# A change to a kernel

A Trainium2 kernel in Tile. Each change is traced through the code before it is run; then its result is given, and at the end why.

## The inputs

From the reference program:

~~~python
D_MODEL = 1024
BATCH = 1
SEQ = 512
DEPTH = 2
DEC_BATCH = 8
DEC_SEQ = 1
PAST_LEN = 1024
PAGE_SIZE = 128
N_MIXERS = 2
N_ATTN_LAYERS = (DEPTH + 1) // 2
N_SSM_LAYERS = DEPTH // 2
ATTN_GROUPS = ((128, 1), (512, 4), (2048, 16))
N_ATTN_GROUPS = len(ATTN_GROUPS)
ATTN_HEADS = 16
HEAD_DIM = D_MODEL // ATTN_HEADS
ATTN_WIDTH = ATTN_HEADS * HEAD_DIM
ATTN_IN_WIDTH = N_ATTN_GROUPS * 3 * ATTN_WIDTH
ROPE_THETA = 10000.0
SCALE = HEAD_DIM ** -0.5
D_INNER = 2 * D_MODEL
SSM_HEAD_DIM = 64
SSM_HEADS = D_INNER // SSM_HEAD_DIM
SSM_GROUPS = 8
HEADS_PER_GROUP = SSM_HEADS // SSM_GROUPS
D_STATE = 128
CONV_K = 4
CONV_DIM = D_INNER + 2 * SSM_GROUPS * D_STATE
SSM_IN_WIDTH = D_INNER + CONV_DIM + SSM_HEADS
SSD_CHUNK = 128
D_FF = 4 * D_MODEL
ALPHA = (2 * DEPTH) ** 0.25
BETA = (8 * DEPTH) ** -0.25
LN_EPS = 1e-5
RMS_EPS = 1e-5
kernel_name = 'hybrid_dilated_attn_ssd_decoder_step'
F32 = jnp.float32
~~~

The reference program's inputs, by name, type and shape:

~~~text
x_prompt: float32 [1, 512, 1024]
x_sample: float32 [8, 1, 1024]
cache_kv_w128: float32 [1, 8, 128, 2, 16, 64]
cache_kv_w512: float32 [1, 8, 512, 2, 16, 64]
cache_kv_w2048: float32 [1, 8, 1024, 2, 16, 64]
state_ssm: float32 [1, 8, 32, 64, 128]
state_conv: float32 [1, 8, 3, 4096]
attn_w_in: float32 [1, 1024, 9216]
attn_w_out: float32 [1, 1024, 1024]
ssm_w_in: float32 [1, 1024, 6176]
ssm_conv_w: float32 [1, 4, 4096]
ssm_conv_b: float32 [1, 4096]
ssm_dt_bias: float32 [1, 32]
ssm_a_log: float32 [1, 32]
ssm_d: float32 [1, 32]
ssm_norm_w: float32 [1, 2048]
ssm_w_out: float32 [1, 2048, 1024]
mlp_w1: float32 [2, 1024, 4096]
mlp_w2: float32 [2, 4096, 1024]
ln_mix_g: float32 [2, 1024]
ln_mix_b: float32 [2, 1024]
ln_ffn_g: float32 [2, 1024]
ln_ffn_b: float32 [2, 1024]
~~~

## The kernel

This version passes the check below. Parts that the changes do not touch are left out, as marked.

~~~python
import math
from contextlib import ExitStack
import concourse.bass as bass
import concourse.tile as tile
from concourse import mybir
from concourse._compat import with_exitstack
F32 = mybir.dt.float32
F32R = mybir.dt.float32r
I32 = mybir.dt.int32
AF = mybir.ActivationFunctionType
ALU = mybir.AluOpType
AX = mybir.AxisListType
PSUM = bass.MemoryType.PSUM
DRAM = bass.MemoryType.DRAM
P = 128
D = 1024
KD = D // P
SEQ = 512
NB = 8
NT = SEQ + NB
HALF = NT // 2
PAST = 1024
NH = 16
E = 64
SCALE = E ** -0.5
ALPHA = 4 ** 0.25
EPS = 1e-5
NEG = -1.0e30
C_ID, C_U, C_M0, C_M2, C_SEL, C_HM, C_COS, C_SIN, C_END = 0, 128, 256, 512, 640, 768, 770, 770 + NT, 770 + 2 * NT
NDB, NSB, NVB = 3, 3, 2
NU = 46
UW = 2 * NT
WRAW = 4
def cols(part):
    return part if isinstance(part, slice) else slice(part * HALF, (part + 1) * HALF)
class Lane:
    def __init__(self):
        self.todo = []
        self.cur = None
    def add(self, gen):
        self.todo.append(gen)
    def step(self, first):
        if self.cur is None:
            if first or not self.todo:
                return
            self.cur = self.todo.pop(0)
        try:
            next(self.cur)
        except StopIteration:
            self.cur = None
    @property
    def busy(self):
        return self.cur is not None or bool(self.todo)
class Slice:
    def __init__(self, srcs, kind="std", shape=None, uses=2):
        self.srcs, self.kind, self.shape, self.uses = srcs, kind, shape or (KD, P), uses
        self.raw, self.out = [], []
        self.loaded = self.done = self.last_use = None
class Net:
    def __init__(self, ctx, tc, ins, outs):
        self.ctx, self.tc, self.nc = ctx, tc, tc.nc
        self.I, self.O = ins, outs
        pool = lambda **kw: ctx.enter_context(tc.tile_pool(bufs=1, **kw))
# ... lines 64 to 81 left out
    def unit(self, name, dtype=F32):
        return self.up.tile([P, UW], dtype, name=name, tag="U", bufs=NU)
    def pair(self, name, dtype=F32):
        t = self.unit(name, dtype)
        return t[:, 0:NT], t[:, NT:UW]
    def lane(self, name):
        return self.lanes.setdefault(name, Lane())
    def after(self, n, fn):
        self.n_timers += 1
        self.timers.append((self.now + n, self.n_timers, fn))
    def run_lanes(self, timers):
        if timers:
            due = sorted(t for t in self.timers if t[0] <= self.now)
            self.timers = [t for t in self.timers if t[0] > self.now]
            for _, _, fn in due:
                fn()
        for lane in list(self.lanes.values()):
            lane.step(timers)
    def slot(self, work, evac):
        out = work() if work else None
        self.run_lanes(True)
        self.feed()
        if evac:
            evac(out)
        self.run_lanes(False)
        self.now += 1
    @property
    def pending(self):
        return bool(self.timers) or any(x.busy for x in self.lanes.values())
    def drain(self):
        while self.pending:
            self.slot(None, None)
    def feed(self, first=False):
        if self.half_split:
            self.split_lo()
        if self.n_split < len(self.slices):
# ... lines 118 to 120 left out
            used = sum(len(x.out) for x in self.w_live)
            if s.loaded is not None and (s.loaded < self.now or first) and used + need <= self.wbuf:
                self.split_hi(s)
                self.w_live.append(s)
                self.n_split += 1
        while self.n_load < len(self.slices):
            s = self.slices[self.n_load]
            self.raw_live = [x for x in self.raw_live if x.done is None or x.done >= self.now and not first]
            if sum(len(x.srcs) for x in self.raw_live) + len(s.srcs) > WRAW:
                break
            for src in s.srcs:
                t = self.unit("wraw")[:, 0:D]
                self.nc.sync.dma_start(out=t.rearrange("p (a b) -> p a b", a=s.shape[0]), in_=src)
                s.raw.append(t)
            s.loaded = self.now
            self.raw_live.append(s)
            self.n_load += 1
            if self.n_load > 8 and self.n_load % self.copy_every == 0:
                self.copy_some(1)
    def split_hi(self, s):
        nc = self.nc
        for _ in range(2 if s.kind == "qk" else 1):
            s.out.append((self.unit("whi", F32R)[:, 0:D], self.unit("wlo", F32R)[:, 0:D]))
        todo = []
        if s.kind == "qk":
            for ab in range(2):
                hi, lo = s.out[ab]
                for i, raw in enumerate(s.raw):
                    src = raw.rearrange("p (k h a e) -> p k h a e", k=KD, h=2, a=2)[:, :, :, ab, :]
                    dh = hi.rearrange("p (k i h e) -> p k i h e", k=KD, i=2, h=2)[:, :, i]
                    dl = lo.rearrange("p (k i h e) -> p k i h e", k=KD, i=2, h=2)[:, :, i]
                    nc.scalar.activation(out=dh, in_=src, func=AF.Copy)
                    todo.append((dl, src, dh))
        else:
            hi, lo = s.out[0]
            nc.scalar.activation(out=hi, in_=s.raw[0], func=AF.Copy)
            todo.append((lo, s.raw[0], hi))
        self.half_split = (s, todo)
    def split_lo(self):
        s, todo = self.half_split
        for lo, src, hi in todo:
            self.nc.vector.tensor_tensor(out=lo, in0=src, in1=hi.bitcast(F32), op=ALU.subtract)
        s.done = self.now
        self.half_split = None
    def weights(self, s, i=0, m=0, width=P):
        while s.done is None:
            self.feed(True)
        s.last_use = self.now
        s.uses -= 1
        hi, lo = s.out[i]
        return [(hi[:, at:at + P], lo[:, at:at + P]) for at in range(m * P, D, width)]
    def plan_copies(self):
        for src, dst, first, n in (
            (self.I["cache_kv_w2048"], self.O[9], 0, PAST),
            (self.I["cache_kv_w512"], self.O[8], 1, 511),
            (self.I["cache_kv_w128"], self.O[7], 1, 127),
        ):
            s = src[0].rearrange("b t k h e -> b t (k h e)")
            d = dst[0].rearrange("b t k h e -> b t (k h e)")
            step = 128
            for b in range(NB):
# ... lines 182 to 185 left out
    def copy_some(self, n):
        for _ in range(n):
            if self.copies:
                d, s = self.copies.pop()
                self.nc.sync.dma_start(out=d, in_=s)
    def split(self, hi, lo, src):
        self.nc.scalar.activation(out=hi, in_=src, func=AF.Copy)
        self.nc.vector.tensor_tensor(out=lo, in0=src, in1=hi.bitcast(F32), op=ALU.subtract)
    def bank(self, tag, name, bufs):
        return self.ps.tile([P, 512], F32, name=name, tag=tag, bufs=bufs)
    def dense(self, w, x, half):
        cs = cols(half)
        tag = self.dense_banks[self.n_dense % len(self.dense_banks)]
        self.n_dense += 1
        out = self.bank(tag, "psd", NDB if tag == "D" else NVB)[:, 0:cs.stop - cs.start]
        n = 0
        for (wh, wl), (xh, xl) in zip(w, x):
            for a, b in ((wh, xh), (wh, xl), (wl, xh)):
                self.nc.tensor.matmul(out, a, b[:, cs], start=n == 0, stop=n == 3 * len(w) - 1)
                n += 1
        return out
    def evac(self, out, in_):
        self.evac_turn += 1
        if self.evac_turn % 2:
            self.nc.scalar.activation(out=out, in_=in_, func=AF.Copy)
        else:
            self.nc.vector.tensor_copy(out, in_)
    def setup(self):
        nc = self.nc
        self.cb = self.cp.tile([P, C_COS], F32, name="cb")
        trig = self.unit("trig")
        self.ident = self.cb[:, C_ID:C_ID + P]
        self.upper = self.cb[:, C_U:C_U + P]
        self.m0 = self.cb[:, C_M0:C_M0 + 256]
        self.m2 = self.cb[:, C_M2:C_M2 + P]
        self.cossin = trig.rearrange("p (a t) -> p a t", a=2)
        self.sel = self.cb[0:2, C_SEL:C_SEL + P]
        self.hmask = self.cb[:, C_HM:C_HM + 2]
        nc.sync.dma_start(out=self.ident, in_=self.I["consts"][:, C_ID:C_ID + P])
        self.trig = trig
        self.ones_d = self.cp.tile([P, P], F32, name="ones_d")
        nc.vector.memset(self.ones_d, 1.0 / D)
        self.ones1 = self.cp.tile([P, 1], F32, name="ones1")
        nc.vector.memset(self.ones1, 1.0)
        self.mhalf = self.cp.tile([P, 8], F32, name="mhalf")
        nc.vector.memset(self.mhalf, -0.5)
        self.lng = self.cp.tile([P, 8, KD], F32, name="lng")
    def norm_params(self):
        nc = self.nc
        t = self.unit("lnrows")[0:8, 0:D]
        for i, nm in enumerate(("ln_mix_g", "ln_mix_b", "ln_ffn_g", "ln_ffn_b")):
            nc.sync.dma_start(out=t[2 * i:2 * i + 2], in_=self.I[nm])
        for _ in range(6):
            yield
        b = self.bank("S", "lnT", NSB)
        for k in range(KD):
            nc.tensor.transpose(b[:, k * 8:(k + 1) * 8], t[:, k * P:(k + 1) * P], self.ident[0:8, 0:8])
        yield
        nc.vector.tensor_copy(self.lng, b[:, 0:64].rearrange("p (k r) -> p r k", k=KD))
        yield
    def load_x(self):
        nc = self.nc
        x = [self.pair("x", F32R) for _ in range(KD)]
        toks = [self.unit("xtok")[:, 0:D] for _ in range(4)]
        ts = self.unit("xtoks")[0:NB, 0:D]
        def load(i):
            nc.sync.dma_start(out=toks[i], in_=self.I["x_prompt"][0, i * P:(i + 1) * P, :])
        for i in range(3):
            load(i)
        self.feed(True)
        load(3)
        nc.sync.dma_start(out=ts, in_=self.I["x_sample"].rearrange("b o d -> (b o) d"))
# ... lines 258 to 266 left out
        def rest():
            for kk in range(0, KD, 4):
                b = self.bank("S", "xT", NSB)
                for k in range(4):
                    nc.tensor.transpose(b[:, k * P:(k + 1) * P], toks[3][:, (kk + k) * P:(kk + k + 1) * P], self.ident)
                for k in range(4):
                    self.split(x[kk + k][0][:, c:SEQ], x[kk + k][1][:, c:SEQ], b[:, k * P:(k + 1) * P])
            b = self.bank("S", "xTs", NSB)
            for k in range(KD):
                nc.tensor.transpose(b[:, k * NB:(k + 1) * NB], ts[:, k * P:(k + 1) * P], self.ident[0:NB, 0:NB])
            for k in range(KD):
                self.split(x[k][0][:, SEQ:NT], x[k][1][:, SEQ:NT], b[:, k * NB:(k + 1) * NB])
        self.after(0, rest)
        return x
    def token_sums(self, bank, at, src, ones, n):
        for i in range(0, n, P):
            t0 = min(i, n - P)
            self.nc.tensor.matmul(bank[:, at + i // P:at + i // P + 1], src[:, t0:t0 + P], ones, start=True, stop=True)
    def rstd(self, name, bank, at, n):
        nb = -(-n // P)
        v = self.sp.tile([P, 2, 5], F32, name=name, tag=name, bufs=2)
        self.nc.scalar.activation(out=v[:, 0, 0:nb], in_=bank[:, at:at + nb], func=AF.Copy)
        self.nc.gpsimd.tensor_tensor(out=v[:, 1, 0:nb], in0=v[:, 0, 0:nb], in1=self.mhalf[:, 0:nb], op=ALU.pow)
        return v[:, 1]
    def to_rows(self, bank, v, i, t0, n):
        self.nc.tensor.matmul(bank[:, t0:t0 + n], v[:, i:i + 1].broadcast_to((P, P)), self.ident[:, P - n:P], start=True, stop=True)
    def norm(self, acc, total, x, which, layer, half):
        nc = self.nc
        cs = slice(half * HALF, (half + 1) * HALF)
        bank = self.bank("S", "ln", NSB)
        row = bank[:, 0:HALF]
        yield
        nc.tensor.matmul(row, self.ones_d, total, start=True, stop=True)
# ... lines 300 to 310 left out
        for _ in range(3):
# ... lines 312 to 315 left out
        for _ in range(3 if which == layer == half == 0 else 1):
# ... lines 317 to 351 left out
    def attn_layer(self, plan):
# ... lines 353 to 360 left out
        def part(k):
            parts[k] = self.pair("opart", F32R)
            self.split(parts[k][0], parts[k][1], o[k])
        def residual(m):
            if m % 2 == 0:
                acc.extend(self.pair("acc"))
            nc.vector.tensor_tensor(out=acc[m], in0=x[m][0].bitcast(F32), in1=x[m][1].bitcast(F32), op=ALU.add)
# ... lines 368 to 386 left out
        self.copy_every = 2
        def out_slot(ks, m, half, evac):
            def work():
                w = []
                for i in ks:
                    w += self.weights(sl_out[i][m // 4], m=m % 4, width=512)
                return self.dense(w, [parts[k] for i in ks for k in (2 * i, 2 * i + 1)], half)
            self.slot(work, evac)
# ... lines 395 to 406 left out
    def add_to(self, acc, m, half, alpha=None, total=None):
        nc = self.nc
        cs = cols(half)
        def f(ps):
            a = acc[m][:, cs]
            if alpha:
                nc.vector.scalar_tensor_tensor(out=a, in0=a, scalar=alpha, in1=ps, op0=ALU.mult, op1=ALU.add)
            else:
                nc.vector.tensor_tensor(out=a, in0=a, in1=ps, op=ALU.add)
            if total is not None:
                if m == 1:
                    nc.vector.tensor_tensor(out=total, in0=acc[0][:, cs], in1=a, op=ALU.add)
                elif m > 1:
                    nc.vector.tensor_tensor(out=total, in0=total, in1=a, op=ALU.add)
        return f
    def finish_sublayer(self, last, acc, which, layer):
        x = [self.pair("x", F32R) for _ in range(KD)]
        self.dense_banks = "DDDVV"
        tot = self.unit("ln_tot")
        self.wbuf = max(self.wbuf, 10)
        for half in range(2):
            total = tot[:, half * HALF:(half + 1) * HALF]
            for m in range(KD):
                last(m, half, self.add_to(acc, m, half, total=total))
            self.lane("N").add(self.norm(acc, total, x, which, layer, half))
        return x
    def mlp_plan(self, layer):
        w1 = self.I["mlp_w1"][layer].rearrange("(k p) (q m f) -> p k q m f", p=P, q=4, m=KD)
        w2 = self.I["mlp_w2"][layer].rearrange("(q k p) (m f) -> p q k m f", p=P, q=4, m=KD)
        sl1, sl2 = [], []
        for q in range(4):
            sl1.append([Slice([w1[:, :, q, m]]) for m in range(KD)])
            sl2.append([Slice([w2[:, q, :, m]]) for m in range(KD)])
            self.slices += sl1[-1] + sl2[-1]
        return sl1, sl2
    def mlp(self, plan, x, acc):
# ... lines 443 to 446 left out
        for q in range(4):
            h = [self.pair("hid", F32R) for _ in range(KD)]
            def hidden(m, half):
                cs = slice(half * HALF, (half + 1) * HALF)
                def f(ps):
                    t = self.unit("relu")[:, 0:2 * HALF].rearrange("p (i t) -> p i t", i=2)
                    nc.scalar.activation(out=t[:, 0], in_=ps, func=AF.Relu)
                    nc.scalar.activation(out=t[:, 1], in_=t[:, 0], func=AF.Square)
                    def hi():
                        nc.scalar.activation(out=h[m][0][:, cs], in_=t[:, 1], func=AF.Copy)
                    def lo():
                        nc.vector.tensor_tensor(out=h[m][1][:, cs], in0=t[:, 1], in1=h[m][0][:, cs].bitcast(F32), op=ALU.subtract)
                    if q == 3 and m == KD - 1 and half:
                        hi()
                        lo()
                    else:
                        self.after(1, hi)
                        self.after(1 if m == KD - 1 else 2, lo)
                return f
            order = [(m, half) for half in range(2) for m in range(KD)] if q == 0 else [(m, half) for m in range(KD) for half in range(2)]
# ... lines 467 to 474 left out
    def project_qk(self, g, x, cur, sqk):
        nc = self.nc
        F1, F2 = self.pair("F")
        if g != 1:
            cur["K2"] = list(self.pair("K"))
        K = cur["K2"].pop(0)
        cur["F1"][g], cur["F2"][g] = F1, K
        m = {}
        def rope_a(half):
            def f(p1):
                c0 = half * HALF
                m[half] = self.unit("ropem").rearrange("p (i t) -> p i t", i=4)
                nc.vector.tensor_tensor(out=m[half][:, 0:2], in0=p1.unsqueeze(1).broadcast_to((P, 2, HALF)),
                                        in1=self.cossin[:, :, c0:c0 + HALF], op=ALU.mult)
            return f
        def rope_b(half):
            def f(p2):
                c0 = half * HALF
                cs = slice(c0, c0 + HALF)
                t = m[half]
                nc.vector.tensor_tensor(out=t[:, 2:4], in0=p2.unsqueeze(1).broadcast_to((P, 2, HALF)),
                                        in1=self.cossin[:, :, cs], op=ALU.mult)
                nc.vector.tensor_tensor(out=F1[:, cs], in0=t[:, 0], in1=t[:, 3], op=ALU.subtract)
                nc.vector.tensor_tensor(out=F2[:, cs], in0=t[:, 2], in1=t[:, 1], op=ALU.add)
                if half:
                    self.after(1, gather)
                    self.after(2, heads)
            return f
        def gather():
            lo, hi = slice(0, 64), slice(64, P)
            nc.scalar.activation(out=K[lo], in_=F1[hi], func=AF.Copy)
            nc.scalar.activation(out=K[hi], in_=F2[hi], func=AF.Copy)
            nc.scalar.activation(out=F1[hi], in_=F2[lo], func=AF.Copy)
        def heads():
            kz = self.unit("Kz")[:, 0:2 * SEQ].rearrange("p (h t) -> p h t", h=2)
            src = K[:, 0:SEQ] if g == 0 else K[:, 0:SEQ].rearrange("p (m r) -> p r m", r=4)
            for h in range(2):
                dst = kz[:, h] if g == 0 else kz[:, h].rearrange("p (r m) -> p r m", r=4)
                nc.scalar.activation(out=dst, in_=src, func=AF.Copy, scale=self.hmask[:, h:h + 1])
            cur["Kz"][g] = kz
        for half in range(2):
            self.slot(lambda: self.dense(self.weights(sqk, 0), x, half), rope_a(half))
            self.slot(lambda: self.dense(self.weights(sqk, 1), x, half), rope_b(half))
    def project_v(self, g, x, cur, sv):
        if g != 1:
            cur["V2"] = list(self.pair("V"))
        V = cur["V"][g] = cur["V2"].pop(0)
        def keep_v(half):
            def f(pv):
                self.nc.scalar.activation(out=V[:, half * HALF:(half + 1) * HALF], in_=pv, func=AF.Copy)
            return f
        for half in range(2):
            self.slot(lambda: self.dense(self.weights(sv), x, half), keep_v(half))
    def blocks(self, t, g):
        if g == 0:
            return [t[:, i * P:(i + 1) * P] for i in range(4)]
        return [t[:, r:SEQ:4] for r in range(4)]
    NK = (P, P, 67)
    CACHE = (("cache_kv_w128", 1, P), ("cache_kv_w512", 4, P), ("cache_kv_w2048", 16, 64))
    def load_cache(self, c, g, kv, cur):
        nm, step, n = self.CACHE[g]
        src = self.I[nm][0].rearrange("b t k (c h) e -> t b k c (h e)", h=2)
        src = src[0:(n - 1) * step + 1:step, :, :, c, :]
        t = self.unit("cache")[:, 0:D].rearrange("p (b f) -> p b f", b=NB)
        self.nc.sync.dma_start(out=t[0:n], in_=src[:, :, kv, :])
        cur["cv" if kv else "ck"][g] = t
    def new_rows(self, c, g, cur, bank, at, ts):
        nc = self.nc
        n = len(ts)
        rows = self.sp.tile([NB, 3, P], F32, name="newrows", tag="newrows", bufs=2)[:, 0:n]
        nc.scalar.activation(out=rows, in_=bank[0:NB, 0:n * P].rearrange("p (t f) -> p t f", t=n), func=AF.Copy)
        ks = self.O[7 + g][0].rearrange("b t k (c h) e -> b t k c (h e)", h=2)
        def store():
            nc.sync.dma_start(out=cur["scr"][at:at + n, g].rearrange("t b f -> b t f"), in_=rows)
            i = max(at, 1)
            nc.sync.dma_start(out=ks[:, ks.shape[1] - 1, i - 1:at + n - 1, c, :], in_=rows[:, i - at:])
            cur["stored"].add((g, at + n))
        self.after(1, store)
    def attn_values(self, c, g, cur, late=True):
        nc = self.nc
        V = cur["V"][g]
        vb = self.blocks(V, g)
        if g != 1:
            cur["Vt2"] = list(self.pair("Vt"))
        Vt = cur["Vt2"].pop(0)[:, 0:SEQ].rearrange("p (i f) -> p i f", i=4)
        out = self.O[2 + g][0, 0].rearrange("t k (c h) e -> t k c (h e)", h=2)[:, :, c, :]
        b = self.bank("S", "vT", NSB)
        for i in range(4):
            nc.tensor.transpose(b[:, i * P:(i + 1) * P], vb[i], self.ident)
        if late:
            bn = self.bank("S", "nT", NSB)
            nc.tensor.transpose(bn[0:NB, 0:P], V[:, SEQ:NT], self.ident)
        yield
        nc.scalar.activation(out=Vt.rearrange("p i f -> p (i f)"), in_=b, func=AF.Copy)
        cur["Vt"][g] = Vt
        if late:
            self.new_rows(c, g, cur, bn, 2, [V])
        def store():
            if g == 0:
                nc.sync.dma_start(out=out[:, 1, :], in_=Vt[:, 3, :])
            else:
                nc.sync.dma_start(out=out.rearrange("(m r) k f -> m r k f", r=4)[:, :, 1, :], in_=Vt)
        self.after(1, store)
        yield
    def attn_scores(self, c, g, cur, o, late):
        nc = self.nc
        F1, F2 = cur["F1"][g], cur["F2"][g]
        kb = self.blocks(F2, g)
        out = self.O[2 + g][0, 0].rearrange("t k (c h) e -> t k c (h e)", h=2)[:, :, c, :]
        self.load_cache(c, g, 0, cur)
        if not late:
            yield from self.attn_values(c, g, cur, False)
        if late:
            yield
            yield
        bk = self.bank("S", "kT", NSB)
        natural = lambda t: t.rearrange("p (h a e) -> p a h e", h=2, a=2)
        ident = self.ident.rearrange("p (a h e) -> p a h e", a=2, h=2)
        for i in ((3,) if g == 0 else range(4)):
            nc.tensor.transpose(natural(bk[:, i * P:(i + 1) * P]), kb[i], ident)
        ts = [F1, F2] if late else [F1, F2, cur["V"][g]]
        bn = self.bank("S", "nT", NSB)
        for i, t in enumerate(ts):
            row = bn[0:NB, i * P:(i + 1) * P]
            if i < 2:
                nc.tensor.transpose(natural(row), t[:, SEQ:NT], ident)
            else:
                nc.tensor.transpose(row, t[:, SEQ:NT], self.ident)
        yield
        if g == 0:
            cur["scr"] = self.dp.tile([3, 3, NB, P], F32, name="newscr", tag="newscr", bufs=2)
            cur["ss"] = self.sp.tile([P, 3, 16], F32, name="ss", tag="ss", bufs=2)
            cur["st"] = self.sp.tile([P, 2, 4, 2, 3, 2], F32, name="st", tag="st", bufs=2)
        scr, ss = cur["scr"], cur["ss"]
        self.new_rows(c, g, cur, bn, 0, ts)
        if g != 1:
            cur["Kt2"] = list(self.pair("Kt"))
        Kt = cur["Kt2"].pop(0)[:, 0:SEQ].rearrange("p (i f) -> p i f", i=4)
        if g == 0:
            nc.vector.tensor_copy(Kt[:, 3, :], bk[:, 3 * P:4 * P])
        else:
            nc.vector.tensor_copy(Kt.rearrange("p i f -> p (i f)"), bk)
        def store():
            if g == 0:
                nc.sync.dma_start(out=out[:, 0, :], in_=Kt[:, 3, :])
            else:
                nc.sync.dma_start(out=out.rearrange("(m r) k f -> m r k f", r=4)[:, :, 0, :], in_=Kt)
        nk = self.NK[g]
        old = 64 if g == 2 else P
        def spread():
            if g == 2:
                nc.sync.dma_start(out=cur["ck"][2][64:nk], in_=scr[1])
            cur["qb"] = self.unit("qb")[:, 0:D].rearrange("p (b f) -> p b f", b=NB)
            nc.sync.dma_start(out=cur["qb"][0:old], in_=scr[0, g].unsqueeze(0).broadcast_to((old, NB, P)))
            if g == 2:
                nc.sync.dma_start(out=cur["qb"][64:nk], in_=scr[0])
        def prod():
            q = cur["qb"]
            nc.vector.tensor_tensor(out=q[0:nk], in0=q[0:nk], in1=cur["ck"][g][0:nk], op=ALU.mult)
            cur["qp", g] = q
        def total():
            nc.vector.tensor_reduce(out=ss[0:nk, g, :], in_=cur["qp", g][0:nk].rearrange("p b (h e) -> p (b h) e", h=2), axis=AX.X, op=ALU.add)
        self.after(1, store)
        self.after(3, spread)
        self.after(5, prod)
        self.after(6, total)
        if g == 2:
            for i, d in ((0, 4), (1, 6), (2, 7)):
                self.after(d, lambda i=i: self.load_cache(c, i, 1, cur))
            self.after(7, lambda: self.lane("C").add(self.attn_sample(c, cur, o)))
        yield
        st = cur["st"]
        neg = self.sp.tile([P, 2, 4], F32, name="neg", tag="neg", bufs=2)
        kz = cur["Kz"][g]
        both = lambda t: t.rearrange("p (h k) -> p h k", h=2)
        pts = []
        for js in ((0,), (1,), (2,), (3,)) if g == 0 else ((0, 1), (2, 3)):
            if not pts:
                pts = list(self.pair("prob"))
            pt = pts.pop(0)
            b = self.bank("S", "s", NSB)
            tiles, q0 = [], 0
            for j in js:
                if g == 0:
                    n = P if j == 0 else 2 * P
                    k0 = max(j - 1, 0) * P
                    q, ks = F1[:, j * P:(j + 1) * P], slice(k0, k0 + n)
                    mask = self.m0[:, 2 * P - n:2 * P]
                else:
                    n = P
                    q, ks = F1[:, j:SEQ:4], slice(j * P, (j + 1) * P)
                    mask = self.m0[:, P:2 * P] if g == 1 else self.m2
                nc.tensor.matmul(both(b[:, q0:q0 + 2 * n]), q, kz[:, :, ks], start=True, stop=True)
                for h in range(2):
                    cs = slice(q0, q0 + n)
                    tiles.append((b[:, cs], pt[:, cs], mask, st[:, 1 if g else 0, j, h, g], neg[:, h, j:j + 1]))
                    for i in range(n // P):
                        key = j if g else j - (n // P - 1) + i
                        cur["P"][g, h, j, key] = pt[:, q0 + i * P:q0 + (i + 1) * P]
                    q0 += n
            a, j1 = 1 if g else 0, js[-1] + 1
            mx, ng = st[:, a, js[0]:j1, :, g, 0], neg[:, :, js[0]:j1].rearrange("p h j -> p j h")
            yield
            for sc, pr, mask, one, _ in tiles:
                nc.vector.tensor_tensor_reduce(out=pr, in0=sc, in1=mask, scale=1.0, scalar=NEG,
                                               op0=ALU.add, op1=ALU.max, accum_out=one[:, 0:1])
            nc.vector.tensor_scalar(out=ng, in0=mx, scalar1=-SCALE, scalar2=None, op0=ALU.mult)
            self.after(1, lambda tiles=tiles: self.exps(tiles))
            yield
        if g == 0:
            def turn():
                for j in range(4):
                    nc.gpsimd.dma_start(out=st[32 * j:32 * j + 32, 1, :, :, 0], in_=st[:, 0, j, :, 0])
            self.after(3, turn)
        if g == 2:
            self.after(2, lambda: self.lane("B").add(self.attn_apply(c, cur, o)))
    def exps(self, tiles):
        for _, pr, _, st, ng in tiles:
            self.nc.scalar.activation(out=pr, in_=pr, func=AF.Exp, scale=SCALE, bias=ng, accum_out=st[:, 1:2])
    def attn_apply(self, c, cur, o):
        nc = self.nc
# ... lines 696 to 698 left out
        for _ in range(6 if c < KD - 1 else 11):
            yield
        v = st.rearrange("p a j h g x -> p (a j h) g x")
        fac = self.sp.tile([P, 2, 4, 2, 3], F32, name="fac", tag="fac")
        f = fac.rearrange("p a j h g -> p (a j h) g")
        den = self.sp.tile([P, 16, 3], F32, name="den", tag="den")
        m = self.sp.tile([P, 2, 16], F32, name="facm", tag="facm")
        row = lambda i: m[:, i].unsqueeze(2).broadcast_to((P, 16, 3))
        nc.vector.tensor_reduce(out=m[:, 0], in_=v[:, :, :, 0], axis=AX.X, op=ALU.max)
        nc.vector.tensor_tensor(out=f, in0=v[:, :, :, 0], in1=row(0), op=ALU.subtract)
        nc.scalar.activation(out=f, in_=f, func=AF.Exp, scale=SCALE)
        yield
        yield
        nc.vector.tensor_tensor(out=den, in0=f, in1=v[:, :, :, 1], op=ALU.mult)
        nc.vector.tensor_reduce(out=m[:, 1], in_=den, axis=AX.X, op=ALU.add)
        nc.vector.reciprocal(out=m[:, 1], in_=m[:, 1])
        nc.vector.tensor_tensor(out=f, in0=f, in1=row(1), op=ALU.mult)
        groups, blocks = [], []
        for j in range(4):
            keys = (0,) if j == 0 else (j - 1, j)
            blocks += [(0, j, i, i == keys[0], i == keys[-1]) for i in keys]
        groups = [blocks[0:4], blocks[4:7]]
        blocks = [(g, r, r, g == 1, g == 2) for r in range(4) for g in (1, 2)]
        groups += [blocks[0:4], blocks[4:8]]
        def scale(i):
            for g, j, key, _, _ in groups[i]:
                for h in range(2):
                    pt = cur["P"][g, h, j, key]
                    f = fac[:, 1 if g else 0, j, h, g:g + 1]
                    if h:
                        nc.scalar.activation(out=pt, in_=pt, func=AF.Copy, scale=f)
                    else:
                        nc.vector.tensor_scalar(out=pt, in0=pt, scalar1=f, scalar2=None, op0=ALU.mult)
        scale(0)
        yield
        yield
# ... lines 735 to 738 left out
        def products(n):
            for _ in range(min(n, len(pv))):
                bank, h, j, vt, pr, first, last = pv.pop(0)
                hs = slice(64 * h, 64 * h + 64)
                nc.tensor.matmul(bank[hs, j * P:(j + 1) * P], vt[:, hs], pr, start=first, stop=last)
        for i, grp in enumerate(groups):
            new = []
            for h in range(2):
                b = self.bank("S", "pT", NSB)
                for n, (g, j, key, _, _) in enumerate(grp):
                    nc.tensor.transpose(b[:, n * P:(n + 1) * P], cur["P"][g, h, j, key], self.ident)
                products(4)
                yield
                if h == 0:
                    pT = self.pair("pT")
                w = len(grp) * P
                self.evac(pT[h][:, 0:w], b[:, 0:w])
                new.append(pT[h][:, 0:SEQ].rearrange("p (i f) -> p i f", i=4))
                if h == 0 and i + 1 < len(groups):
                    scale(i + 1)
                yield
            while any(g not in cur["Vt"] for g, _, _, _, _ in grp):
                yield
                yield
# ... lines 763 to 765 left out
        while pv:
            products(4)
            yield
            yield
        nc.scalar.activation(out=o[c][:, 0:SEQ], in_=oN, func=AF.Copy)
        yield
        ov = o[c][:, 0:SEQ].rearrange("p (m r) -> p m r", r=4)
        nc.vector.tensor_tensor(out=ov, in0=ov, in1=oR.rearrange("p (r m) -> p m r", r=4), op=ALU.add)
        yield
    def attn_sample(self, c, cur, o):
# ... lines 776 to 784 left out
        sm = self.sp.tile([16, 8], F32, name="sm", tag="sm")
        pr = self.sp.tile([16, 3 * P], F32, name="spr", tag="spr")
# ... lines 787 to 800 left out
        sp = self.sp.tile([P, 3, 16], F32, name="sp", tag="sp")
# ... lines 802 to 827 left out
    def ssd_params(self):
# ... lines 829 to 835 left out
        nw = self.sp.tile([16, P], F32, name="nwrows", tag="nwrows")
        nc.sync.dma_start(out=nw, in_=self.I["ssm_norm_w"].rearrange("l (j p) -> (l j) p", p=P))
        dd = self.sp.tile([2, 16], F32, name="drows", tag="drows")
        nc.sync.dma_start(out=dd, in_=self.I["ssm_d"].rearrange("l (j h) -> (l h) j", h=2))
        self.dtb = self.sp.tile([P, 2, 32], F32, name="dtb", tag="dtb")
# ... lines 841 to 843 left out
        for _ in range(8):
# ... lines 845 to 859 left out
        self.nwd = self.sp.tile([P, 2, 16], F32, name="nwd", tag="nwd")
        nc.vector.tensor_copy(self.nwd.rearrange("p a j -> p (a j)"), b[:, 0:32])
        nc.vector.tensor_scalar(out=cv[:, :, 24:29], in0=cv[:, :, 24:29], scalar1=0.5, scalar2=None, op0=ALU.mult)
        cs = self.sp.tile([P, 32, NB], F32, name="cs", tag="cs")
# ... lines 864 to 870 left out
        self.cs = cs
        self.ones256 = self.sp.tile([P, P], F32, name="ones256", tag="ones256")
        nc.vector.memset(self.ones256, 1.0 / 256.0)
        self.onesf = self.sp.tile([P, P], F32, name="onesf", tag="onesf")
        nc.vector.memset(self.onesf, 1.0)
        self.dtx = self.sp.tile([P, 16, NB], F32, name="dtx", tag="dtx")
        yield
    def ssd_dt(self, dtT):
        nc = self.nc
        NC = 4
        small = lambda nm, sh: self.sp.tile([P] + sh, F32, name=nm, tag=nm)
# ... lines 882 to 921 left out
        scr = self.dp.tile([2, 32, NB], F32, name="dtscr", tag="dtscr")
# ... lines 923 to 937 left out
        self.acs = self.dp.tile([32, SEQ], F32, name="acs", tag="acs")
# ... lines 939 to 946 left out
        for _ in range(6):
# ... lines 948 to 951 left out
    def conv(self, raw, t, ti):
        nc = self.nc
        w = self.cv[:, ti, 24:29]
        nc.scalar.activation(out=t[:, 0:SEQ], in_=raw[:, 0:SEQ], func=AF.Identity, scale=w[:, 3:4], bias=w[:, 4:5])
        def taps():
            nc.vector.scalar_tensor_tensor(out=t[:, SEQ:NT], in0=raw[:, SEQ:NT], scalar=w[:, 3:4], in1=self.cs[:, ti], op0=ALU.mult, op1=ALU.add)
            for j in (1, 2, 3):
                nc.vector.scalar_tensor_tensor(out=t[:, j:SEQ], in0=raw[:, 0:SEQ - j], scalar=w[:, 3 - j:4 - j], in1=t[:, j:SEQ], op0=ALU.mult, op1=ALU.add)
        self.after(1, taps)
# ... lines 961 to 968 left out
        both = lambda g, tiles: [(sl[g][i], g, i, half) for i in tiles for half in range(2)]
# ... lines 970 to 984 left out
        for s, _, _, _ in order:
# ... lines 986 to 996 left out
        def keep_dt(half):
            def f(ps):
                nc.scalar.activation(out=dtT[96:P, half * HALF:(half + 1) * HALF], in_=ps[96:P], func=AF.Copy)
                if half:
                    self.lane("D").add(self.ssd_dt(dtT))
            return f
        def out_slot(s, i, m, half, evac):
            ks = range(4 * i, 4 * i + 4)
            while any(k not in parts for k in ks):
                self.slot(None, None)
            self.slot(lambda: self.dense(self.weights(s, m=m % 2, width=256), [parts[k] for k in ks], half), evac)
# ... lines 1008 to 1017 left out
        def end(m, half, evac):
            ss = (2, 3) if half else (3,)
            self.slot(lambda: self.dense([w for i in ss for w in self.weights(last[i - 2][m // 2], m=m % 2, width=256)],
                                         [parts[k] for i in ss for k in range(4 * i, 4 * i + 4)], half), evac)
# ... lines 1022 to 1024 left out
        cur = {"g": g, "parts": parts, "ab": {}, "z": 0}
        conv_tile = (16 + g, 24 + g, 2 * g, 2 * g + 1)
        raws, outs = [], []
        def keep(i, half):
            cs = slice(half * HALF, (half + 1) * HALF)
            def f(ps):
                nc.scalar.activation(out=raws[i][:, cs], in_=ps, func=AF.Copy)
                if half:
                    self.conv(raws[i], outs[i], conv_tile[i])
                    if i == 3:
                        self.after(2, lambda: self.lane("A").add(self.ssd_front(cur, raws, outs)))
            return f
        def gate(i, half):
            z = cur["zz"][i - 4][:, half * HALF:(half + 1) * HALF]
            def f(ps):
                nc.scalar.activation(out=z, in_=ps, func=AF.Tanh, scale=0.5)
                def times():
                    nc.vector.scalar_tensor_tensor(out=z, in0=z, scalar=1.0, in1=ps, op0=ALU.add, op1=ALU.mult)
                    cur["z"] += 1
                self.after(1, times)
            return f
        def evac(i, half):
            if half == 0:
                if i in (0, 2):
                    raws.extend(self.pair("raw"))
                    outs.extend(self.pair("conv"))
                if i == 4:
                    cur["zz"] = self.pair("zz")
            return (gate if i > 3 else keep)(i, half)
        return evac
    def ssd_front(self, cur, raws, outs):
        nc = self.nc
        g = cur["g"]
        B, C = outs[0], outs[1]
        X = outs[2:4]
# ... lines 1060 to 1067 left out
        def silu():
            for i in range(4):
                nc.vector.scalar_tensor_tensor(out=outs[i], in0=raws[i], scalar=1.0, in1=outs[i], op0=ALU.add, op1=ALU.mult)
        self.after(1, silu)
        def store():
            for a, n, c in ((0, 256, 256 * g), (256, P, 2048 + P * g), (384, P, 3072 + P * g)):
                nc.sync.dma_start(out=self.O[6][0, 0, :, c:c + n], in_=rows[0:3, a:a + n])
                nc.sync.dma_start(out=self.O[11][0, :, 2, c:c + n], in_=rows[3:11, a:a + n])
        self.after(1, store)
        def load_ab(j):
            t = self.unit("ab").rearrange("p (h l) -> p h l", h=2)[:, :, 0:SEQ]
            h0 = 4 * g + 2 * j
            nc.sync.dma_start(out=t, in_=self.acs[h0:h0 + 2].unsqueeze(0).broadcast_to((P, 2, SEQ)))
            cur["ab"][j] = t
# ... lines 1082 to 1089 left out
        bcr = self.sp.tile([NB, 2, P], F32, name="bcr", tag="bcr")
        nc.scalar.activation(out=bcr, in_=b[0:NB, 0:2 * P].rearrange("p (t f) -> p t f", t=2), func=AF.Copy)
        pbc = self.sp.tile([P, NB], F32, name="pbc", tag="pbc", bufs=2)
# ... lines 1093 to 1117 left out
        cur.update(pbc=pbc, btok=btok, C=C, X=X)
# ... lines 1119 to 1121 left out
        cur.update(y1=y1, ea=ea, hst=hst, el={})
        def decays(j):
            ab = cur["ab"][j]
            h0 = 4 * g + 2 * j
            el = self.sp.tile([P, 2, 2, 4], F32, name="el", tag="el", bufs=4)
# ... lines 1127 to 1137 left out
            def more():
                nc.scalar.activation(out=el, in_=el, func=AF.Exp)
                for c in range(4):
                    t = ab[:, 0, c * P:(c + 1) * P]
                    nc.vector.tensor_scalar(out=t, in0=t, scalar1=self.acum[:, c, h0:h0 + 1], scalar2=0.0, op0=ALU.subtract, op1=ALU.min)
                self.after(1, lambda: nc.scalar.activation(out=ab[:, 0], in_=ab[:, 0], func=AF.Exp))
# ... lines 1144 to 1160 left out
            def weigh(ab=ab, el=el, xw=xw, xdt=xdt):
                nc.vector.tensor_tensor(out=v4(xw[:, 0:SEQ]), in0=v4(xdt[:, 0:SEQ]),
                                        in1=el[:, 1].rearrange("p h c -> p c h").unsqueeze(3).broadcast_to((P, 4, 2, E)), op=ALU.mult)
                nc.vector.tensor_tensor(out=ab, in0=ab, in1=cbm[:, 0:SEQ].unsqueeze(1).broadcast_to((P, 2, SEQ)), op=ALU.mult)
# ... lines 1165 to 1172 left out
    def ssd_back(self, cur):
# ... lines 1174 to 1176 left out
        for j in range(2):
# ... lines 1178 to 1186 left out
            def run(h4=h4, el=el):
                for c in (1, 2, 3):
                    for h in range(2):
                        a = c * P + 64 * h
                        nc.vector.scalar_tensor_tensor(out=h4[:, a:a + 64], in0=h4[:, a - P:a - P + 64], scalar=el[:, 0, h, c:c + 1],
                                                       in1=h4[:, a:a + 64], op0=ALU.mult, op1=ALU.add)
            self.after(1, run)
            def new_tokens(j=j):
                st = cur["st", j]
                nc.vector.tensor_tensor(out=st, in0=st, in1=cur["Cb"], op=ALU.mult)
# ... lines 1197 to 1218 left out
            if j == 0:
                cur["bc"] = self.sp.tile([P, NB], F32, name="bcs", tag="bcs", bufs=2)
# ... lines 1221 to 1224 left out
            def new_out(j=j, t=t, y1=y1):
                ys = self.sp.tile([P, 2, NB], F32, name="ys", tag="ys", bufs=2)
                xs = X[j][:, SEQ:NT]
                dtx = self.dtx[:, t]
                nc.vector.tensor_reduce(out=ys[:, 0], in_=cur["st", j], axis=AX.X, op=ALU.add)
                nc.vector.tensor_tensor(out=dtx, in0=xs, in1=self.dts[:, 0, t], op=ALU.mult)
                nc.vector.tensor_tensor(out=ys[:, 0], in0=ys[:, 0], in1=self.dts[:, 1, t], op=ALU.mult)
                nc.vector.tensor_tensor(out=ys[:, 1], in0=dtx, in1=cur["bc"], op=ALU.mult)
                nc.vector.tensor_tensor(out=ys[:, 0], in0=ys[:, 0], in1=ys[:, 1], op=ALU.add)
                nc.vector.scalar_tensor_tensor(out=y1[:, SEQ:NT], in0=xs, scalar=self.nwd[:, 1, t:t + 1], in1=ys[:, 0], op0=ALU.mult, op1=ALU.add)
            def gated(j=j, y1=y1):
                if cur["z"] < 2 * j + 2:
                    return self.after(1, gated)
                zz = cur["zz"][j]
                nc.vector.scalar_tensor_tensor(out=y1, in0=y1, scalar=0.5, in1=zz, op0=ALU.mult, op1=ALU.mult)
                self.after(1, lambda: nc.scalar.activation(out=zz, in_=y1, func=AF.Square))
                if j:
                    self.after(2, lambda: self.lane("R").add(self.ssd_rms(cur)))
# ... lines 1243 to 1245 left out
    def ssd_rms(self, cur):
# ... lines 1247 to 1253 left out
        for _ in range(2):
# ... lines 1255 to 1261 left out
        fin = self.sp.tile([P, 2, P], F32, name="fin", tag="fin", bufs=2)
# ... lines 1263 to 1323 left out
    def ln_rows(self):
        self.grow = [self.unit("lnrow")[:, 0:D] for _ in range(2)]
        for t, nm in zip(self.grow, ("ln_ffn_g", "ln_ffn_b")):
            self.nc.sync.dma_start(out=t, in_=self.I[nm][1:2, :].broadcast_to((P, D)))
    def norm_out(self, y, ready, blocks):
        nc = self.nc
        st = self.sp.tile([P, len(blocks), 2, 6], F32, name="bnst", tag="bnst", bufs=2)
        mv = self.sp.tile([P, 3, 4], F32, name="bnmv", tag="bnmv", bufs=2)
# ... lines 1332 to 1344 left out
        for i, (t0, n, _) in enumerate(blocks):
# ... lines 1346 to 1351 left out
        for i, (t0, n, _) in enumerate(blocks):
            m = mv[0:n, i]
            nc.vector.scalar_tensor_tensor(out=m[:, 2:3], in0=m[:, 0:1], scalar=-1.0, in1=m[:, 3:4], op0=ALU.mult, op1=ALU.mult)
        for i, (t0, n, _) in enumerate(blocks):
# ... lines 1356 to 1380 left out
                def evac(ps, add=self.add_to(acc, m, cut)):
                    add(ps)
                    ready.append(m)
# ... lines 1384 to 1386 left out
    def run(self):
        with self.tc.manual_schedule():
# ... lines 1389 to 1392 left out
            self.bscr = [self.dp.tile([2, NB, P], F32, name=f"bscr{g}") for g in range(8)]
# ... lines 1394 to 1404 left out
def tile_kernel(ctx: ExitStack, tc: tile.TileContext, ins, outs):
    Net(ctx, tc, ins, outs).run()
_INS = ['x_prompt', 'x_sample', 'cache_kv_w128', 'cache_kv_w512', 'cache_kv_w2048', 'state_ssm', 'state_conv',
        'attn_w_in', 'attn_w_out', 'ssm_w_in', 'ssm_conv_w', 'ssm_conv_b', 'ssm_dt_bias', 'ssm_a_log', 'ssm_d',
        'ssm_norm_w', 'ssm_w_out', 'mlp_w1', 'mlp_w2', 'ln_mix_g', 'ln_mix_b', 'ln_ffn_g', 'ln_ffn_b']
_OUTS = [((1, 512, 1024), 'float32'), ((8, 1, 1024), 'float32'),
# ... lines 1411 to 1432 left out
def kernel(**inputs):
# ... lines 1434 to 1442 left out
    for name, a in given.items():
        arrays[f"in_{name}_dram"] = a
        ins[name] = nc.dram_tensor(f"in_{name}_dram", a.shape, _mybir.dt.from_np(a.dtype), kind="ExternalInput").ap()
    for i, (shape, dtype) in enumerate(_OUTS):
        dt = _mybir.dt.from_np(_np.dtype(dtype))
        outs.append(nc.dram_tensor(f"out_{i}_dram", shape, dt, kind="ExternalOutput").ap())
# ... lines 1449 to 1453 left out
~~~

## The check

Each version is built for the chip and then run in the instruction-level simulator with its race detector on. The run must end, and the outputs must be finite and agree with the reference within bounds. A version can fail by a data race, a semaphore race, a deadlock, NaN or inf, wrong values, a read of memory that it has not written, or a refusal by the build. The simulator fills memory that was never written with NaN and refuses most reads of bytes that still belong to an earlier tile. Tile gives a tile its slot at its first write; tiles of one tag take their slots in the order in which the code first writes them, while other ready work may be reordered; a deadlock over slots is found when the kernel is built. The race detector takes semaphore waits and drains, with what follows from them, as order. Queue order serves between TensorE's matmuls and transposes, except in the row-tile case below; on another engine it does not order a compute instruction's write after an earlier compute instruction's read, whatever the distance. It also counts as data races, when nothing orders them, two engines on one PSUM bank and 32-partition quadrant, reads included; two matmuls from different row tiles of one tiling mode into one bank and quadrant; and two Pool instructions in which different Q7 cores both read or both write the same 16 partitions, the cores being counted from each operand's start partition. A wait on an engine's compute instruction covers its earlier compute instructions. Most reads of SBUF or PSUM bytes last written under another tensor's name are refused, padding included.

## Change 1, to the kernel above

~~~diff
--- before.py
+++ after.py
@@ -147,8 +147,8 @@
                 hi, lo = s.out[ab]
                 for i, raw in enumerate(s.raw):
                     src = raw.rearrange("p (k h a e) -> p k h a e", k=KD, h=2, a=2)[:, :, :, ab, :]
-                    dh = hi.rearrange("p (k i h e) -> p k i h e", k=KD, i=2, h=2)[:, :, i]
-                    dl = lo.rearrange("p (k i h e) -> p k i h e", k=KD, i=2, h=2)[:, :, i]
+                    dh = hi.rearrange("p (k h i e) -> p k i h e", k=KD, i=2, h=2)[:, :, i]
+                    dl = lo.rearrange("p (k h i e) -> p k i h e", k=KD, i=2, h=2)[:, :, i]
                     nc.scalar.activation(out=dh, in_=src, func=AF.Copy)
                     todo.append((dl, src, dh))
         else:
@@ -498,20 +498,18 @@
                 nc.vector.tensor_tensor(out=F2[:, cs], in0=t[:, 2], in1=t[:, 1], op=ALU.add)
                 if half:
                     self.after(1, gather)
-                    self.after(2, heads)
             return f
         def gather():
-            lo, hi = slice(0, 64), slice(64, P)
-            nc.scalar.activation(out=K[lo], in_=F1[hi], func=AF.Copy)
-            nc.scalar.activation(out=K[hi], in_=F2[hi], func=AF.Copy)
-            nc.scalar.activation(out=F1[hi], in_=F2[lo], func=AF.Copy)
-        def heads():
-            kz = self.unit("Kz")[:, 0:2 * SEQ].rearrange("p (h t) -> p h t", h=2)
-            src = K[:, 0:SEQ] if g == 0 else K[:, 0:SEQ].rearrange("p (m r) -> p r m", r=4)
             for h in range(2):
-                dst = kz[:, h] if g == 0 else kz[:, h].rearrange("p (r m) -> p r m", r=4)
-                nc.scalar.activation(out=dst, in_=src, func=AF.Copy, scale=self.hmask[:, h:h + 1])
-            cur["Kz"][g] = kz
+                a, b = slice(64 * h, 64 * h + 32), slice(64 * h + 32, 64 * h + 64)
+                for d, s in ((a, F1[b]), (b, F2[b])):
+                    if g == 0:
+                        nc.scalar.activation(out=K[d], in_=s, func=AF.Copy)
+                    else:
+                        nc.scalar.activation(out=K[d, 0:SEQ].rearrange("p (r m) -> p r m", r=4),
+                                             in_=s[:, 0:SEQ].rearrange("p (m r) -> p r m", r=4), func=AF.Copy)
+                        nc.scalar.activation(out=K[d, SEQ:NT], in_=s[:, SEQ:NT], func=AF.Copy)
+                nc.scalar.activation(out=F1[b], in_=F2[a], func=AF.Copy)
         for half in range(2):
             self.slot(lambda: self.dense(self.weights(sqk, 0), x, half), rope_a(half))
             self.slot(lambda: self.dense(self.weights(sqk, 1), x, half), rope_b(half))
@@ -579,7 +577,7 @@
     def attn_scores(self, c, g, cur, o, late):
         nc = self.nc
         F1, F2 = cur["F1"][g], cur["F2"][g]
-        kb = self.blocks(F2, g)
+        kb = [F2[:, i * P:(i + 1) * P] for i in range(4)]
         out = self.O[2 + g][0, 0].rearrange("t k (c h) e -> t k c (h e)", h=2)[:, :, c, :]
         self.load_cache(c, g, 0, cur)
         if not late:
@@ -588,18 +586,13 @@
             yield
             yield
         bk = self.bank("S", "kT", NSB)
-        natural = lambda t: t.rearrange("p (h a e) -> p a h e", h=2, a=2)
-        ident = self.ident.rearrange("p (a h e) -> p a h e", a=2, h=2)
         for i in ((3,) if g == 0 else range(4)):
-            nc.tensor.transpose(natural(bk[:, i * P:(i + 1) * P]), kb[i], ident)
+            nc.tensor.transpose(bk[:, i * P:(i + 1) * P], kb[i], self.ident)
         ts = [F1, F2] if late else [F1, F2, cur["V"][g]]
         bn = self.bank("S", "nT", NSB)
         for i, t in enumerate(ts):
             row = bn[0:NB, i * P:(i + 1) * P]
-            if i < 2:
-                nc.tensor.transpose(natural(row), t[:, SEQ:NT], ident)
-            else:
-                nc.tensor.transpose(row, t[:, SEQ:NT], self.ident)
+            nc.tensor.transpose(row, t[:, SEQ:NT], self.ident)
         yield
         if g == 0:
             cur["scr"] = self.dp.tile([3, 3, NB, P], F32, name="newscr", tag="newscr", bufs=2)
@@ -645,14 +638,9 @@
         yield
         st = cur["st"]
         neg = self.sp.tile([P, 2, 4], F32, name="neg", tag="neg", bufs=2)
-        kz = cur["Kz"][g]
-        both = lambda t: t.rearrange("p (h k) -> p h k", h=2)
-        pts = []
-        for js in ((0,), (1,), (2,), (3,)) if g == 0 else ((0, 1), (2, 3)):
-            if not pts:
-                pts = list(self.pair("prob"))
-            pt = pts.pop(0)
-            b = self.bank("S", "s", NSB)
+        for js in ((0, 1), (2, 3)) if g == 0 else (range(4),):
+            pts = self.pair("prob")
+            bs = [self.bank("S", "s", NSB) for _ in range(2)]
             tiles, q0 = [], 0
             for j in js:
                 if g == 0:
@@ -664,14 +652,15 @@
                     n = P
                     q, ks = F1[:, j:SEQ:4], slice(j * P, (j + 1) * P)
                     mask = self.m0[:, P:2 * P] if g == 1 else self.m2
-                nc.tensor.matmul(both(b[:, q0:q0 + 2 * n]), q, kz[:, :, ks], start=True, stop=True)
+                cs = slice(q0, q0 + n)
                 for h in range(2):
-                    cs = slice(q0, q0 + n)
+                    hs, b, pt = slice(64 * h, 64 * h + 64), bs[h], pts[h]
+                    nc.tensor.matmul(b[:, cs], q[hs], F2[hs, ks], start=True, stop=True)
                     tiles.append((b[:, cs], pt[:, cs], mask, st[:, 1 if g else 0, j, h, g], neg[:, h, j:j + 1]))
                     for i in range(n // P):
                         key = j if g else j - (n // P - 1) + i
                         cur["P"][g, h, j, key] = pt[:, q0 + i * P:q0 + (i + 1) * P]
-                    q0 += n
+                q0 += n
             a, j1 = 1 if g else 0, js[-1] + 1
             mx, ng = st[:, a, js[0]:j1, :, g, 0], neg[:, :, js[0]:j1].rearrange("p h j -> p j h")
             yield
~~~

### Trace

1. The diff, in order.
 - `split_hi`: the column order of `dh` and `dl` inside each 128-column block goes from (i h e) to (h i e).
 - `project_qk`: the `heads` timer, the `Kz` unit (tag U) and the use of `hmask` go. `gather` becomes six or ten ScalarE copies on 32-partition ranges, and K columns 0:512 are stored residue-major when `g != 0`.
 - `attn_scores`: `kb` becomes contiguous slices of F2, and the transposes lose `natural` and the viewed `ident`.
 - Score loop: one bank with both heads in one matmul becomes two S banks, one per head. Each matmul contracts 64 partitions. `js` becomes (0,1),(2,3) for g = 0 and `range(4)` otherwise.

2. Weight layout. `src` is `raw` at k*128 + h*64 + ab*32 + e. The new destination is k*128 + h*64 + i*32 + e. For i = 0 and 1 with h = 0, 1 and e = 0..31, each block's 128 columns are covered exactly once. k and h have steps 128 and 64 over 8 by 2, in range of 1024. The low part uses the same view as the high part, so both agree. Projected partitions become: 0-31 q of head 0, 32-63 k of head 0, 64-95 q of head 1, 96-127 k of head 1, with p1 the first rotary half and p2 the second.

3. Does RoPE still find the right angle per partition? `rope_a` and `rope_b` multiply by `self.cossin` row by row. The old order was i*64 + h*32 + e and the new one is h*64 + i*32 + e, so a partition's e is p mod 32 in both. The table's content is filled in unprinted lines. The earlier correct result needs rows that depend on e alone, the same for each i and h, so the permutation of the four 32-row blocks changes nothing. F1 = p1·cos − p2·sin and F2 = p2·cos + p1·sin are unaltered.

4. `gather` by hand, h = 0: a = 0:32, b = 32:64. `K[a] = F1[b]` takes the first half of k; `K[b] = F2[b]` takes the second half; then `F1[b] = F2[a]` puts the second half of q beside the first half in F1[a]. h = 1 does the same at 64:96 and 96:128. F1 and K end as (h, a, e), the natural feature order. The copy into F1[b] overwrites what K[a] read. It comes after in the code, and Tile tracks that write-after-read through its access history and generates the wait. The old `F1[hi]` copy needed the same edge. Starts 0, 32, 64, 96 with 32 partitions are quadrant ranges, on ScalarE in SBUF.

5. Is all of K written? For g = 0 each copy covers all NT = 520 columns. For g = 1, 2 the first copy writes 0:512, `(r m)` receiving `(m r)` viewed as r m, so column r*128 + m holds token 4m + r; the second writes 512:520. Four partition ranges, every column: no unwritten bytes. Two halves of one K unit serve g = 0 and 1, a fresh one g = 2, through the unchanged `cur["K2"]`.

6. Readers of K. `kb[i]` is `F2[:, i*P:(i+1)*P]`: for g ≠ 0 block r with m ascending, which is what `blocks` gave with step 4. For g = 0 only block 3 is transposed, columns 384:512, matching. The transposed rows are now feature-natural without `natural`, so the Kt stores and `new_rows` receive the order they had. Columns SEQ:NT of F1 and F2 are likewise natural. V's transpose is untouched. Could `attn_sample` read the F tiles in their old order? Its lines are partly left out; the printed path feeds it `scr`, `ss` and the cache, all natural.

7. Scores. `F1[:, j:SEQ:4][hs]` is [64, 128], and `F2[hs, ks]` is [64, n]; both start at partition 64h, as row tiles require. Summing over 64 partitions of head h equals the old sum over 128 with the other head zeroed by `hmask`. For g = 0, first trip: j = 0 n = 128 at 0:128, j = 1 n = 256 at 128:384. Second: j = 2 at 0:256 and j = 3 at 256:512, with keys from 128 and 256. For g ≠ 0: four blocks of 128, ending at 512. A bank holds 512 fp32, and a prob half has 520 columns. `cur["P"]` slices use `q0 + i*P` in the head's own half, before `q0 += n`.

8. Do two row tiles meet in one bank? h = 0 writes `bs[0]` only and h = 1 `bs[1]` only; two live tiles never share a bank. When a slot rotates (NSB = 3), a bank of head 1 can next serve head 0. That write must wait for the old tile's VectorE reads, which waited for the old matmuls, so the two row tiles are ordered by semaphores. Each matmul is its own `start=True, stop=True` group on disjoint columns, so the cleared written-bits harm no open sum; the Trainium skill on PSUM says only bits, not data, are cleared.

9. Maxima and sums. For `range(4)`, `js[0]` is 0 and `js[-1] + 1` is 4: `mx` is [P, 4, 2] and `ng` [P, 4, 2] after its rearrange. All eight `accum_out` entries precede the multiply. `exps` then reads the eight biases written by it. For g = 0, each trip covers two j.

10. The lane runs faster: can a timer now see a replaced `cur["qb"]`? `spread` at T+3 sets it and `prod` at T+5 reads it. T falls in the first half of slot n. For g = 1: matmuls in n's second half, reads in n+1's first, end in n+1's second. The next generator starts no earlier than n+2's second half, needs two yields and the transposes, so T' is n+4 and its spread n+7. `prod` at n+5 sees its own buffer. g = 0 has one more trip, hence more room.

11. Other timers. The last `exps` is at +1, `turn` at +3 and the `attn_apply` lane at +2 with six or more half-slots. So P and the statistics are emitted before use. `load_cache` and `attn_sample` count from g = 2's own T, whose place in the generator is unaltered.

12. Slots. Two S banks now live over one half-slot. `bk` with `bn` already held two in the same kind of half-slot, with `attn_apply` adding one `pT` bank: three, the size of the tag. A fourth from lane C would wait on VectorE reads of the older score banks, which follow matmuls already queued. Exact lane order is partly unseen, so a cycle is not excluded completely. The prob units are two for g = 0 and one otherwise, as before; tag U loses `Kz`.

13. Weighing. No fault follows from the printed lines. The riskiest new access is the pair of 64-row matmuls running at once; `bs[h]` with one bank per head closes it. The next risk, the layout shift, is closed by `F1[b] = F2[a]` with the plain transposes. The forecast is that the version passes, the remaining doubt being slot order on S in unseen lanes.

Verdict before the run: it passes the check (chance of passing: 85 in 100).

### Result

The version passed the check. It also gave the right result on a Trainium2 chip.

## Why change 1 passed

A near version failed with a data race:

~~~text
PsumBankConflict: PSUM bank conflict (core 0): PE WRITE(s_563) and the earlier PE WRITE(s_563) both use PSUM bank 5, partitions 0-31, and nothing orders them: the earlier instruction is PE instruction #273 and engine PE is only synchronized with PE instructions through #220. PSUM collision: two Tensor Engine matmuls from different row tiles (stationary operands at SBUF partitions 0 and 64, tiling mode 64x128) write the same PSUM bank quadrant (partitions 0-127 and 0-127) without ordering. The PE array runs different row tiles of one tiling mode concurrently; on trn2 this is NRT error 1004 (PSUM_COLLISION) at 4 or more fp32 columns per matmul and silently wrong sums at 1-2 columns.
[cut]
~~~

From that version to this one:

~~~diff
--- before.py
+++ after.py
@@ -639,10 +639,7 @@
         st = cur["st"]
         neg = self.sp.tile([P, 2, 4], F32, name="neg", tag="neg", bufs=2)
-        pts = []
-        for js in ((0,), (1,), (2,), (3,)) if g == 0 else ((0, 1), (2, 3)):
-            if not pts:
-                pts = list(self.pair("prob"))
-            pt = pts.pop(0)
-            b = self.bank("S", "s", NSB)
+        for js in ((0, 1), (2, 3)) if g == 0 else (range(4),):
+            pts = self.pair("prob")
+            bs = [self.bank("S", "s", NSB) for _ in range(2)]
             tiles, q0 = [], 0
             for j in js:
@@ -656,14 +653,13 @@
                     q, ks = F1[:, j:SEQ:4], slice(j * P, (j + 1) * P)
                     mask = self.m0[:, P:2 * P] if g == 1 else self.m2
+                cs = slice(q0, q0 + n)
                 for h in range(2):
-                    hs = slice(64 * h, 64 * h + 64)
-                    nc.tensor.matmul(b[:, q0 + h * n:q0 + (h + 1) * n], q[hs], F2[hs, ks], start=True, stop=True)
-                for h in range(2):
-                    cs = slice(q0, q0 + n)
+                    hs, b, pt = slice(64 * h, 64 * h + 64), bs[h], pts[h]
+                    nc.tensor.matmul(b[:, cs], q[hs], F2[hs, ks], start=True, stop=True)
                     tiles.append((b[:, cs], pt[:, cs], mask, st[:, 1 if g else 0, j, h, g], neg[:, h, j:j + 1]))
                     for i in range(n // P):
                         key = j if g else j - (n // P - 1) + i
                         cur["P"][g, h, j, key] = pt[:, q0 + i * P:q0 + (i + 1) * P]
-                    q0 += n
+                q0 += n
             a, j1 = 1 if g else 0, js[-1] + 1
             mx, ng = st[:, a, js[0]:j1, :, g, 0], neg[:, :, js[0]:j1].rearrange("p h j -> p j h")
~~~

The riskiest place is the score matmul. Its stationary operand is now `q[hs]`, 64 partitions starting at 0 for head 0 and at 64 for head 1, so the two heads are different row tiles that the PE array may run together. What keeps them apart is `bs = [self.bank("S", "s", NSB) for _ in range(2)]` with `b` taken as `bs[h]`: each head writes its own PSUM tile, and live PSUM tiles do not share a bank.

The near version had one `b` per trip and wrote head h to `b[:, q0 + h * n:q0 + (h + 1) * n]`. The columns were disjoint but the bank was the same. Its message names exactly that: two PE writes to s_563 in bank 5, stationary operands at SBUF partitions 0 and 64, tiling mode 64x128, nothing ordering them. Each matmul writes 128 or 256 fp32 columns, so the 4-column condition of the message is met.

The deciding rule stands in the message and in the Trainium skill's PSUM page: different row tiles of one tiling mode may not write one bank and quadrant at once, and queue order does not separate them. Before the change, one 128-row matmul against `kz`, masked by `hmask`, served both heads, so no pair of row tiles existed.

When a slot of tag S passes from one head to the other, the new write waits for the old tile's VectorE reads, which follow its matmuls.

The trace in hindsight. The forecast was right. Step 8 decided it: `bs[0]` takes only head 0 and `bs[1]` only head 1, and slot reuse is ordered through the VectorE reads. Recounted: six or ten copies, score columns ending at 384 or 512 for g = 0 and 512 otherwise, prob halves of 520, two prob units for g = 0 and one otherwise, and in step 10 `prod` at n+5 against the next `spread` at n+7. Step 3 inferred the content of the table, which unprinted lines fill, from the earlier correct result, and steps 6 and 12 rested partly on unseen `attn_sample` code and lane order. The pass settles the doubt over a build deadlock on S for this version, and the right chip result settles the layout change for the run made.

To carry over. When one full-height matmul is split into matmuls at different stationary start partitions, check that each row tile writes its own PSUM tile; disjoint columns of one bank do not keep them apart.
